# A change to a kernel

A Trainium2 kernel in raw Bass. Each change is traced through the code before it is run; then its result is given, and at the end why.

## The inputs

From the reference program:

~~~python
D_MODEL = 1024
BATCH = 1
SEQ = 2048
DEPTH = 1
DEC_BATCH = 8
DEC_SEQ = 8
PAST_LEN = 16384
PAGE_SIZE = 128
N_META = 16
HEAD_DIM = 64
ATT_HEADS = D_MODEL // HEAD_DIM
KV_HEADS = ATT_HEADS // 4
GQA_GROUP = ATT_HEADS // KV_HEADS
ATT_WIDTH = ATT_HEADS * HEAD_DIM
KV_WIDTH = KV_HEADS * HEAD_DIM
WINDOW = 128
ATT_SCALE = HEAD_DIM ** -0.5
ML_HEADS = 4
ML_WIDTH = D_MODEL
ML_DHEAD = ML_WIDTH // ML_HEADS
CHUNK = 128
ROPE_THETA = 10000.0
RMS_EPS = 1e-6
IN_WIDTHS = (ATT_WIDTH, KV_WIDTH, KV_WIDTH, ATT_WIDTH, ML_WIDTH, ML_WIDTH, ML_WIDTH, ML_WIDTH, ML_WIDTH, ML_HEADS, ML_HEADS, D_MODEL, D_MODEL)
N_IN = sum(IN_WIDTHS)
F_GATE_OFF = sum(IN_WIDTHS[:10])
kernel_name = "hybrid_swa_sink_mlstm_gated_merge_step"
_drawn_inputs = setup_inputs
def setup_inputs(seed: int = 0) -> dict:
    key = jax.random.key(seed)
    ks = jax.random.split(key, 20)
    f32 = jnp.float32
    x_prompt = jax.random.normal(ks[0], (BATCH, SEQ, D_MODEL), f32)
    x_sample = jax.random.normal(ks[1], (DEC_BATCH, DEC_SEQ, D_MODEL), f32)
    cache_win_k = jax.random.normal(ks[2], (DEPTH, DEC_BATCH, WINDOW, KV_HEADS, HEAD_DIM), f32)
    cache_win_v = jax.random.normal(ks[3], (DEPTH, DEC_BATCH, WINDOW, KV_HEADS, HEAD_DIM), f32)
    cache_meta_k = jax.random.normal(ks[4], (DEPTH, DEC_BATCH, N_META, KV_HEADS, HEAD_DIM), f32)
    cache_meta_v = jax.random.normal(ks[5], (DEPTH, DEC_BATCH, N_META, KV_HEADS, HEAD_DIM), f32)
    state_C = 0.05 * jax.random.normal(ks[6], (DEPTH, DEC_BATCH, ML_HEADS, ML_DHEAD, ML_DHEAD), f32)
    state_n = 0.1 * jnp.abs(jax.random.normal(ks[7], (DEPTH, DEC_BATCH, ML_HEADS, ML_DHEAD), f32))
    state_m = jax.random.normal(ks[8], (DEPTH, DEC_BATCH, ML_HEADS), f32)
    meta_tokens = jax.random.normal(ks[9], (N_META, D_MODEL), f32)
    g_pre = 1.0 + 0.05 * jax.random.normal(ks[10], (DEPTH, D_MODEL), f32)
    w_in = jax.random.normal(ks[11], (DEPTH, D_MODEL, N_IN), f32) * (D_MODEL ** -0.5)
    b_in = 0.02 * jax.random.normal(ks[12], (DEPTH, N_IN), f32)
    b_in = b_in.at[:, F_GATE_OFF:F_GATE_OFF + ML_HEADS].add(jnp.linspace(3.0, 6.0, ML_HEADS, dtype=f32))
    sinks = 0.5 * jax.random.normal(ks[13], (DEPTH, ATT_HEADS), f32)
    w_pa = jax.random.normal(ks[14], (DEPTH, ATT_WIDTH, D_MODEL), f32) * (ATT_WIDTH ** -0.5)
    w_pb = jax.random.normal(ks[15], (DEPTH, ML_WIDTH, D_MODEL), f32) * (ML_WIDTH ** -0.5)
    w_out = jax.random.normal(ks[16], (DEPTH, D_MODEL, D_MODEL), f32) * (D_MODEL ** -0.5)
    g_post = 1.0 + 0.05 * jax.random.normal(ks[17], (DEPTH, D_MODEL), f32)
    return {"x_prompt": x_prompt, "x_sample": x_sample,
            "cache_win_k": cache_win_k, "cache_win_v": cache_win_v,
            "cache_meta_k": cache_meta_k, "cache_meta_v": cache_meta_v,
            "state_C": state_C, "state_n": state_n, "state_m": state_m,
            "meta_tokens": meta_tokens, "g_pre": g_pre, "w_in": w_in, "b_in": b_in, "sinks": sinks,
            "w_pa": w_pa, "w_pb": w_pb, "w_out": w_out, "g_post": g_post}
def setup_inputs(seed=0):
    import zlib
    import numpy as np
    out = dict(_drawn_inputs(seed))
    spreads = {}
    factors = {'sinks': 8.0}
    for name, (base, spread) in spreads.items():
        noise = np.random.default_rng([zlib.crc32(name.encode()), seed]).standard_normal(out[name].shape)
        drawn = base * np.exp(spread * noise) if base else spread * noise
        out[name] = __import__('jax').numpy.asarray(drawn.astype(out[name].dtype))
    for name, factor in factors.items():
        out[name] = (out[name] * factor).astype(out[name].dtype)
    return out
~~~

## The kernel

This version passes the check below. Parts that the changes do not touch are left out, as marked.

~~~python
from contextlib import ExitStack
import numpy as np
import concourse.bass as bass
from concourse import mybir
F32 = mybir.dt.float32
F32R = mybir.dt.float32r
ACT = mybir.ActivationFunctionType
ALU = mybir.AluOpType
AX_X = mybir.AxisListType.X
P = 128
D = 1024
KT = D // P
SEQ = 2048
# ... lines 14 to 16 left out
S0 = 64
# ... lines 18 to 20 left out
KVH = 4
GRP = HEADS // KVH
HD = 64
HALF = HD // 2
MROWS = P // GRP
MH = 4
MD = 256
JD = MD // P
NPT = SEQ // P
NT = NPT + 1
# ... lines 31 to 37 left out
C_QM = C_ZA + HEADS * HD
C_KM = C_QM + D
C_VM = C_KM + D
C_OM = C_VM + D
C_ZM = C_OM + D
# ... lines 43 to 46 left out
W_COLS = 5 * MD
STG = 4
def mlstm_chunks(h):
    cols = [c + h * MD + j * P for c in (C_QM, C_KM, C_VM, C_OM, C_ZM) for j in range(MD // P)]
# ... lines 51 to 59 left out
    chunks, ml, at = [], [], []
# ... lines 61 to 75 left out
    last = np.where(r < NMETA, NMETA - 1, np.where(r < S0, r, S0 + DT * sample_of(r) + DT - 1))
# ... lines 77 to 113 left out
        for row in range(P):
# ... lines 115 to 149 left out
    slot = staged(k, c)
# ... lines 151 to 175 left out
def is_last(t):
    return isinstance(t, int) and t == NPT
# ... lines 178 to 181 left out
        def sb(name, shape):
            return ctx.enter_context(nc.sbuf_tensor(name, shape, F32))
        def pb(name):
            return ctx.enter_context(nc.psum_tensor(name, [P, 512], F32))
        def sem(name):
            return k.sem(name)
# ... lines 188 to 501 left out
def load_h(eng, k, n, u, tile, landed_before):
    if landed_before:
        eng.wait_ge(k.h_hi_ready, n - 1)
        eng.wait_ge(k.h_lo_ready, n - 1)
    src = k.h_t[tile] if isinstance(tile, int) else k.h_t[bass.ds(tile, 1)].rearrange("a p j n -> (a p) j n")
    eng.dma_start(k.h_raw[:, u], src).then_inc(k.h_in[u], 16)
# ... lines 508 to 522 left out
        last = nc.tensor.matmul(out, lo[:, j], k.w_hi[:, j, col:col + n], start=False, stop=(j == KT - 1))
# ... lines 524 to 527 left out
        def sb(name, shape, dt=F32):
            return ctx.enter_context(nc.sbuf_tensor(name, shape, dt))
        def pb(name):
            return ctx.enter_context(nc.psum_tensor(name, [P, 512], F32))
        def sem(name):
            return k.sem(name)
# ... lines 534 to 537 left out
        to = sb("ml_to", [P, MD])
# ... lines 539 to 559 left out
        proj_a, proj_b, proj_c = sem("proj_a"), sem("proj_b"), sem("proj_c")
# ... lines 561 to 570 left out
        bias_in = [sem("bias_in0"), sem("bias_in1")]
# ... lines 572 to 575 left out
        c_out, n_tr, n_row = sem("c_out"), sem("n_tr"), sem("n_row")
# ... lines 577 to 1010 left out
def attention(nc, k):
    BASE = MH * NT
# ... lines 1013 to 1015 left out
    with ExitStack() as ctx:
        def sb(name, shape, dt=F32):
            return ctx.enter_context(nc.sbuf_tensor("at_" + name, shape, dt))
        def pb(name):
            return ctx.enter_context(nc.psum_tensor("at_bank_" + name, [P, 512], F32))
        def sem(name):
            return k.sem("at_" + name)
# ... lines 1023 to 1077 left out
        proj_a, proj_b = sem("proj_a"), sem("proj_b")
        qkv_ready, z_ready, rab_ready, rot_ready, bias_in = (sem("qkv_ready"), sem("z_ready"), sem("rab_ready"),
# ... lines 1080 to 1089 left out
        waited, early_in = sem("waited"), sem("early_in")
# ... lines 1091 to 1100 left out
        def _(sp):
            def load_bias(a):
                for c, width, at in ((C_QA, W, QC), (C_KA, HD, KC), (C_VA, HD, VC), (C_ZA, W, ZC)):
                    src = k.b_in[0:1, c + a * width:c + (a + 1) * width]
# ... lines 1105 to 1121 left out
            def y_dram(a, t):
                if isinstance(t, int):
                    return k.y_t[t, :, JD * a:JD * (a + 1), :]
# ... lines 1125 to 1132 stand in the diff
                    load_bias(a + 1)
                if isinstance(t, int) and t == 0 and a + 1 < KVH:
                    for c in range(STG):
                        load_chunk(sp, k, k.AT[a] + 5 + c)
                if not is_first(m, 1):
                    prev = (a - 1, NPT) if isinstance(t, int) and t == 0 else (a, t - 1)
                    sp.wait_ge(yt_ready, m)
                    sp.dma_start(y_dram(*prev), yt[:, 1 - u]).then_inc(y_out[1 - u], 16)
# ... lines 1141 to 1148 stand in the diff
                        sp.dma_start(om[0, 0, :, a], kvo[0:NMETA, j]).then_inc(kv_out, 16)
                        for b in range(NB):
                            sp.dma_start(osm[0, b, WIN - DT:, a], kvo[S0 + DT * b:S0 + DT * (b + 1), j]).then_inc(kv_out, 16)
# ... lines 1152 to 1157 left out
            run_steps(sp, KVH, slot)
            sp.wait_ge(yt_ready, last_m + 1)
            sp.dma_start(y_dram(KVH - 1, NPT), yt[:, last_m % 2]).then_inc(y_out[last_m % 2], 16)
# ... lines 1161 to 1168 stand in the diff
            nc.gpsimd.memset(kt[:, :], 0.0).then_inc(setup, 1)
# ... lines 1170 to 1429 left out
        def _(pe):
# ... lines 1431 to 1511 left out
            def samples(a, m, u):
# ... lines 1513 to 1540 left out
                for i in range(2):
                    o = (p_t, p_o)[i]
                    cols = slice(i * HD, (i + 1) * HD)
                    pe.wait_ge(smp_act, c0 + 7 + i)
                    T.matmul(o[:, cols], spt[:, i, P:2 * P], vmeta[:, kc], start=True, stop=False, skip_group_check=True)
                    T.matmul(o[:, cols], spt[:, i, 2 * P:], vs[:, key_slot(a, m % 2), :], start=False, stop=False,
                             skip_group_check=True)
# ... lines 1548 to 1561 left out
LW = 512
KH = KT // 2
NA = 4
N_PASS = 5
GA, PA, GB, PB, OUT = range(N_PASS)
N_ITEM = 1 + NPT // 2
N_PAIR_ITEMS = N_ITEM - 1
N_SINGLE, N_PAIR = 4, 7
N_PROD = N_SINGLE + N_PAIR * N_PAIR_ITEMS
Q_ALL = N_PASS * N_PROD
# ... lines 1572 to 1609 stand in the diff
            return ctx.enter_context(nc.sbuf_tensor("tl_" + name, shape, dt))
        def pb(name):
# ... lines 1612 to 1618 stand in the diff
        u2 = sb("u2", [P, LW])
        p5 = sb("p5", [P, LW])
        p7 = sb("p7", [P, LW])
# ... lines 1622 to 1627 left out
        mt = bias[:, 0:D].rearrange("p (j n) -> p j n", n=P)
        gpost, junk = e[:, 2], e[:, 3]
        bank_x, bank_y, bank_z = [pb("x0"), pb("x1")], [pb("y0"), pb("y1")], [pb("z0"), pb("z1")]
        bank_t = [pb("t0"), pb("t1")]
        w_in = [sem(f"w_in{i}") for i in range(N_SLOT)]
        raw_in = [sem("raw_in0"), sem("raw_in1")]
        sums_ready, a_hi, a_lo, prod = sem("sums_ready"), sem("a_hi"), sem("a_lo"), sem("prod")
        t1_ready, u2_ready, u2b_ready = sem("t1_ready"), sem("u2_ready"), sem("u2b_ready")
        p5_ready, p7_ready, s5_ready = sem("p5_ready"), sem("p7_ready"), sem("s5_ready")
        c11_ready, c12_ready, c21_ready, c22_ready = sem("c11"), sem("c12"), sem("c21"), sem("c22")
        c_out = [sem("c_out0"), sem("c_out1")]
        e_in = [sem(f"e_in{i}") for i in range(4)]
# ... lines 1640 to 1646 stand in the diff
        def raw_block(g, row, half):
            return raw[g % 2][:, row, half * KH:(half + 1) * KH, :]
# ... lines 1649 to 1700 stand in the diff
            def load_bias(col):
# ... lines 1702 to 1708 stand in the diff
                        sp.dma_start(e[S0:P, 0], k.x_sample.rearrange("b t d -> (b t) d")).then_inc(e_in[0], 16)
                    else:
                        sp.dma_start(e[:, row], k.x_prompt[0, (t - 1) * P:t * P]).then_inc(e_in[row], 16)
                else:
                    sp.wait_ge(c_out[row], 16 * row_uses(STORING, g - N_ITEM, row))
                    sp.dma_start(e[:, row], (k.ga_t if s == PA else k.gb_t)[t]).then_inc(e_in[row], 16)
            def load_pa(g, row):
                if row_uses((PB,), g, row) > 1:
                    sp.wait_ge(merged[row], row_uses((PB,), g, row) - 1)
                sp.dma_start(e[:, 2 + row], k.pa_t[tile_rows(g)[row]]).then_inc(e_in[2 + row], 16)
            def store(g, row):
                s, t = g // N_ITEM, tile_rows(g)[row]
                if s in GATING:
# ... lines 1722 to 1757 stand in the diff
                    load_raw(g + 1)
# ... lines 1759 to 1766 stand in the diff
                if g is not None and g // N_ITEM in (PA, PB) and g % N_ITEM == 0:
                    load_e(g, 0)
# ... lines 1769 to 1775 stand in the diff
                    store(g, 0)
                g = begun(q - 2)
                if g is not None and g // N_ITEM == PB and g % N_ITEM:
                    load_pa(g, 0)
                g = ended(q - 2, 1)
# ... lines 1781 to 1787 stand in the diff
                    store(g, 0)
                g = ended(q - 4, 0)
# ... lines 1790 to 1803 stand in the diff
        def _(pool):
            G = nc.gpsimd
            def make_sums(g, which):
# ... lines 1807 to 1836 stand in the diff
            def finish(g, row):
                if g < 0 or row >= len(tile_rows(g)):
                    return
                s = g // N_ITEM
                if s == PB:
                    pool.wait_ge(scaled[row], row_uses(SCALING, g, row))
# ... lines 1843 to 1857 stand in the diff
                finish(g - 1, 0)
                if g + 1 < G_ALL:
                    make_sums(g + 1, 0)
                finish(g - 1, 1)
                if g + 1 < G_ALL:
                    make_sums(g + 1, 1)
                if g == G_ALL:
                    break
# ... lines 1866 to 1872 stand in the diff
                        pool.wait_ge(u2b_ready, m + 1 if s == GA else m + 1 - N_PAIR_ITEMS)
# ... lines 1874 to 1880 stand in the diff
                    G.tensor_tensor(c[:, 1, LW:D], p5[:, :], p7[:, :], ALU.add).then_inc(c22_ready, 1)
        @block.scalar
        def _(act):
            A = nc.scalar
            def split_operand(q):
                g, j = N_ITEM * place(q)[0] + place(q)[1], place(q)[2]
                if sum_count(g, j) is not None:
                    act.wait_ge(sums_ready, sum_count(g, j))
                else:
                    if g:
                        act.wait_ge(raw_in[g % 2], raw_count(g))
                if q >= NA:
                    act.wait_ge(prod, q - NA + 1)
                A.activation(a_part(q, 0), operand(g, j), ACT.Copy,
                             scale=-1.0 if negated(g, j) else 1.0).then_inc(a_hi, 1)
            def gate(g, row):
                if row == 0:
                    act.wait_ge(c11_ready, g + 1)
                    act.wait_ge(c12_ready, g + 1)
                else:
                    act.wait_ge(c21_ready, pairs_before(g) + 1)
# ... lines 1902 to 1908 stand in the diff
                else:
                    act.wait_ge(c21_ready, pairs_before(g) + 1)
                    act.wait_ge(c22_ready, pairs_before(g) + 1)
                if n == 1:
                    act.wait_ge(merged[1], N_PAIR_ITEMS)
# ... lines 1914 to 1922 left out
# ... lines 1923 to 1938 stand in the diff
                    s, i, j = place(q - 1)
# ... lines 1940 to 1963 stand in the diff
                    if g and row < len(tile_rows(g - 1)):
                        if (g - 1) // N_ITEM in GATING:
# ... lines 1966 to 1975 left out
        def _(dve):
            V = nc.vector
            def split_operand(q):
                g, j = N_ITEM * place(q)[0] + place(q)[1], place(q)[2]
                dve.wait_ge(a_hi, split_count(q + 1))
                hi = a_part(q, 0).bitcast(F32)
                if negated(g, j):
                    V.scalar_tensor_tensor(out=a_part(q, 1), in0=operand(g, j), scalar=-1.0, in1=hi,
                                           op0=ALU.mult, op1=ALU.subtract).then_inc(a_lo, 1)
                else:
                    V.tensor_tensor(a_part(q, 1), operand(g, j), hi, ALU.subtract).then_inc(a_lo, 1)
            def scale_row(g, row, cols):
                dve.wait_ge(e_in[row], 16 * row_uses(SCALING, g, row))
                V.scalar_tensor_tensor(out=c[:, row, cols], in0=e[:, row, cols], scalar=1.0, in1=c[:, row, cols],
# ... lines 1990 to 1998 stand in the diff
                    V.tensor_tensor(c[:, 0, cols], bank[:, :], bias[:, cols], ALU.add).then_inc(ready, 1)
                elif s == OUT:
                    V.tensor_copy(c[:, 0, cols], bank[:, :]).then_inc(ready, 1)
                else:
                    dve.wait_ge(e_in[0], 16 * row_uses(SCALING, g, 0))
                    V.scalar_tensor_tensor(out=c[:, 0, cols], in0=e[:, 0, cols], scalar=1.0, in1=bank[:, :],
                                           op0=ALU.add, op1=ALU.mult).then_inc(ready, 1)
                    if j == 3:
                        dve.wait_ge(c11_ready, g + 1)
                        dve.wait_ge(c12_ready, g + 1)
                        dve.sem_inc(scaled[0], 1)
            def evict_pair(g, j):
                s, par, m = g // N_ITEM, g % 2, pairs_before(g)
                if j == P1 and s in GATING:
                    if m:
                        dve.wait_ge(u2_ready, m)
                        dve.wait_ge(c12_ready, g)
                        dve.wait_ge(s5_ready, m)
                    V.tensor_tensor(t1[:, :], bank_x[par][:, :], bias[:, 0:LW], ALU.add).then_inc(t1_ready, 1)
                elif j == P6:
                    dve.wait_ge(t1_ready, m + 1)
                    if m:
                        dve.wait_ge(c21_ready, m)
                        dve.wait_ge(c12_ready, g)
# ... lines 2023 to 2034 left out
                elif j == P3:
# ... lines 2036 to 2039 left out
                    if s in (PA, PB):
                        dve.wait_ge(c11_ready, g + 1)
                        dve.wait_ge(c12_ready, g + 1)
                        scale_row(g, 0, slice(LW, D))
                elif j == P4:
# ... lines 2045 to 2051 stand in the diff
                if n == 1:
                    dve.wait_ge(gpost_in, 16)
                V.reciprocal(rstd[:, row:row + 1], sd[:, row:row + 1]).then_inc(rstd_ready, 1)
# ... lines 2055 to 2072 stand in the diff
                    dve.wait_ge(c21_ready, pairs_before(g - 1) + 1)
                    dve.wait_ge(c22_ready, pairs_before(g - 1) + 1)
                    scale_row(g - 1, 1, slice(0, D))
                for row in range(2):
                    g = begins(q - 1 - 2 * row)
                    if g and row < len(tile_rows(g - 1)) and (g - 1) // N_ITEM == OUT:
                        norm_row(g - 1, row)
        @block.tensor
# ... lines 2081 to 2111 stand in the diff
                    if j == P1 and g > 1:
# ... lines 2113 to 2119 stand in the diff
                    elif j == P7:
                        pe.wait_ge(u2_ready, m + 1)
                    elif j == P3:
                        pe.wait_ge(p5_ready, m + 1)
                    elif j == P4:
# ... lines 2125 to 2134 stand in the diff
                product(q)
# ... lines 2136 to 2139 left out
def hybrid_layer(nc, k):
    with ExitStack() as ctx:
        def sb(name, shape, dt=F32):
            return ctx.enter_context(nc.sbuf_tensor(name, shape, dt))
        def sem(name):
            return ctx.enter_context(nc.semaphore(name))
        k.sem = sem
        k.chunks, k.ML, k.AT = all_chunks()
        k.landed, slot_total = [], [0] * (2 * STG)
# ... lines 2149 to 2151 left out
        k.h_t = nc.dram_tensor("h_t", [NT, P, KT, P], F32).ap()
        k.y_t = nc.dram_tensor("y_t", [NT, P, 2 * KT, P], F32).ap()
        k.rows_t = nc.dram_tensor("rows_t", [MH * NT, 2, P], F32).ap()
# ... lines 2155 to 2157 left out
        k.m_t = nc.dram_tensor("m_t", [NT, P, KT, P], F32).ap()
        k.w_split = nc.dram_tensor("w_split", [N_PASS, N_PAIR, P, 2, KH, LW], F32).ap()
        k.weights = (k.w_in[:, C_GA:C_GA + D], k.w_pa, k.w_in[:, C_GB:C_GB + D], k.w_pb, k.w_out)
# ... lines 2161 to 2167 stand in the diff
        k.h_lo = k.a_all[:, 1].rearrange("p (u i) j n -> p u (i j) n", u=2)
# ... lines 2169 to 2171 left out
        k.h_in = [sem("h_in0"), sem("h_in1")]
# ... lines 2173 to 2181 left out
        def sb(name, shape, dt=F32):
            return ctx.enter_context(nc.sbuf_tensor(name, shape, dt))
# ... lines 2184 to 2198 left out
def mixers(nc, k):
    k.mixer_sems = []
    stage_sem = k.sem
    def mixer_sem(name):
        k.mixer_sems.append(nc.alloc_semaphore(name=name))
        return k.mixer_sems[-1]
    k.sem = mixer_sem
# ... lines 2206 to 2213 stand in the diff
    k.sem = stage_sem
# ... lines 2215 to 2230 left out
        self.w_in, self.w_pa, self.w_pb, self.w_out = ins["w_in"][0], ins["w_pa"][0], ins["w_pb"][0], ins["w_out"][0]
# ... lines 2232 to 2239 left out
        self.o_y_p, self.o_y_s, self.o_p_wk, self.o_p_wv, self.o_p_mk = (
            outs["y_p"], outs["y_s"], outs["p_wk"], outs["p_wv"], outs["p_mk"])
# ... lines 2242 to 2260 left out
~~~

## The check

Each version is built for the chip and then run in the instruction-level simulator with its race detector on. The run must end, and the outputs must be finite and agree with the reference within bounds. A version can fail by a data race, a semaphore race, a deadlock, NaN or inf, wrong values, a read of memory that it has not written, or a refusal by the build. The simulator fills memory that was never written with NaN and refuses most reads of bytes that still belong to an earlier tile. The race detector takes semaphore waits and drains, with what follows from them, as order. Queue order serves between TensorE's matmuls and transposes, except in the row-tile case below; on another engine it does not order a compute instruction's write after an earlier compute instruction's read, whatever the distance. It also counts as data races, when nothing orders them, two engines on one PSUM bank and 32-partition quadrant, reads included; two matmuls from different row tiles of one tiling mode into one bank and quadrant; and two Pool instructions in which different Q7 cores both read or both write the same 16 partitions, the cores being counted from each operand's start partition. A wait on an engine's compute instruction covers its earlier compute instructions. Most reads of SBUF or PSUM bytes last written under another tensor's name are refused, padding included.

## Change 1, to the kernel above

~~~diff
--- before.py
+++ after.py
@@ -1125,8 +1125,7 @@
                 return k.y_t[bass.ds(t, 1), :, JD * a:JD * (a + 1), :].rearrange("o p j n -> (o p) j n")
             def slot(a, t, m, u, half):
                 nxt = isinstance(t, int) and t >= NPT - 1
-                if not (is_last(t) and a == KVH - 1):
-                    load_h(sp, k, BASE + m + 2, u, t - (NPT - 1) if nxt else t + 2, True)
+                load_h(sp, k, BASE + m + 2, u, t - (NPT - 1) + (a + 1) // KVH if nxt else t + 2, True)
                 if isinstance(t, int) and t == 0 and a + 1 < KVH:
                     sp.wait_ge(z_ready, m + 1)
                     sp.wait_ge(qkv_ready, m + 1)
@@ -1141,8 +1140,15 @@
                 if isinstance(t, int) and t == 0 and a + 1 == KVH:
                     sp.wait_ge(k.w_lo_ready, len(k.chunks))
                     sp.wait_ge(k.w_hi_ready, len(k.chunks))
-                    for n in range(N_EARLY):
-                        sp.dma_start(k.w_early[:, n].bitcast(F32), k.w_split[0, NEED[n]]).then_inc(early_in, 16)
+                    sp.wait_ge(proj_a, m)
+                    sp.wait_ge(proj_b, m)
+                    for slot in range(4):
+                        load_block(sp, k, 0, slot, None, early_in)
+                if is_last(t) and a + 1 == KVH:
+                    sp.wait_ge(proj_a, m + 1)
+                    sp.wait_ge(proj_b, m + 1)
+                    for slot in range(4, N_PAIR):
+                        load_block(sp, k, 0, slot, None, early_in)
                 if isinstance(t, int) and t == 0:
                     sp.wait_ge(kvo_ready, 4 * a + 2)
                     for j, (om, osm) in enumerate(((k.o_p_mk, k.o_s_wk), (k.o_p_mv, k.o_s_wv))):
@@ -1161,8 +1167,9 @@
             for s in y_out:
                 sp.wait_ge(s, 16 * (last_m + 1) // 2)
             sp.wait_ge(kv_out, 16 * KVH * (2 * NB + 4))
-            sp.wait_ge(early_in, 16 * N_EARLY)
+            sp.wait_ge(early_in, 16 * (N_PAIR + 1))
             sp.wait_ge(k.h_lo_ready, (MH + KVH) * NT + 1)
+            sp.wait_ge(k.h_in[1], 16 * ((MH + KVH) * NT // 2 + 1))
         @block.gpsimd
         def _(pool):
             nc.gpsimd.memset(vs[:, :, :], 0.0).then_inc(setup, 1)
@@ -1572,38 +1579,74 @@
 G_ALL = N_PASS * N_ITEM
 B11, T1, T2, B21, T3, B22, T4 = range(7)
 PREP = (B11, T1, B21, T3, B22, T2, T4)
-NEED = (B11, B21, B22, T3, T1, T2, T4)
+FORMER = {T2: T1, B21: T2, T3: T4, B22: T3, T4: B22}
 N_SLOT = 9
-N_EARLY = 2
+RING = (0, 2, 3, 1)
+SPLIT_BEFORE = (0, 3)
 R11, R12, R21, R22 = range(4)
 RAW_OF = {B11: R11, T1: R11, T2: R11, B21: R21, T3: R12, B22: R22, T4: R21}
-SINGLE_SLOT = (B11, B21, B22, T3)
+SINGLE_SLOT = (T3, B22, B11, B21)
 P1, P5, P6, P2, P7, P3, P4 = range(7)
 STORING = (GA, PA, GB, OUT)
 SCALING = (PA, PB, OUT)
 GATING = (GA, GB)
 def place(q):
     s, j = q // N_PROD, q % N_PROD
-    if j < N_SINGLE:
-        return s, 0, j
-    return s, 1 + (j - N_SINGLE) // N_PAIR, (j - N_SINGLE) % N_PAIR
+    i = min(j // N_PAIR, N_PAIR_ITEMS)
+    return s, i, j - N_PAIR * i
 def first_product(g):
-    s, i = g // N_ITEM, g % N_ITEM
-    return s * N_PROD + (N_SINGLE + N_PAIR * (i - 1) if i else 0)
+    return g // N_ITEM * N_PROD + N_PAIR * (g % N_ITEM)
+def is_single(g):
+    return g % N_ITEM == N_PAIR_ITEMS
 def begins(q):
     if 0 <= q < Q_ALL:
         s, i, j = place(q)
         return N_ITEM * s + i if j == 0 else None
     return G_ALL if q == Q_ALL else None
 def pairs_before(g):
-    return g - (g + N_ITEM - 1) // N_ITEM
+    return g - g // N_ITEM
 def sums_before(g):
-    return 4 * pairs_before(g) + (g - pairs_before(g))
+    return 4 * pairs_before(g) + g // N_ITEM
 def tile_rows(g):
-    return (0,) if g % N_ITEM == 0 else (2 * (g % N_ITEM) - 1, 2 * (g % N_ITEM))
+    return (0,) if is_single(g) else (2 * (g % N_ITEM) + 1, 2 * (g % N_ITEM) + 2)
+def row_order(g, row):
+    return 2 * (g % N_ITEM) + row
 def row_uses(passes, g, row):
     s, i = g // N_ITEM, g % N_ITEM
-    return (N_ITEM - row) * passes.index(s) + i + 1 - row
+    return (N_ITEM - row) * passes.index(s) + i + 1
+def block_slots():
+    at, spare = [list(range(N_PAIR))], [N_PAIR, N_PAIR + 1]
+    for s in range(1, N_PASS):
+        old = at[-1]
+        at.append([old[FORMER[b]] if b in FORMER else spare[(B11, T1).index(b)] for b in range(N_PAIR)])
+        spare = [old[B11], old[B21]]
+    return at
+SLOT_AT = block_slots()
+def split_count(q):
+    return q - sum(q > p for p in SPLIT_BEFORE)
+def last_use(s, slot):
+    if slot in SINGLE_SLOT:
+        return first_product(N_ITEM * s + N_PAIR_ITEMS) + SINGLE_SLOT.index(slot) + 1
+    return first_product(N_ITEM * s + N_PAIR_ITEMS - 1) + slot + 1
+def freed_by(s, slot):
+    if slot in FORMER:
+        return last_use(s - 1, FORMER[slot])
+    return last_use(s - 2, (B11, B21)[(B11, T1).index(slot)]) if s > 1 else None
+def load_count(s, slot):
+    at = SLOT_AT[s][slot]
+    return (32 if at == 6 else 16) * sum(SLOT_AT[r].count(at) for r in range(1, s + 1))
+def load_block(eng, k, s, slot, w_rest, landed):
+    at = SLOT_AT[s][slot]
+    src = k.w_split[s, slot]
+    if at == 6:
+        for a in range(2):
+            eng.dma_start(k.w_all[:, a, :, 2 * LW:W_COLS].bitcast(F32),
+                          src[:, :, :, a * (LW // 2):(a + 1) * (LW // 2)].rearrange("p a t n -> p (a t) n")).then_inc(landed, 16)
+    elif 2 <= at < 6:
+        eng.dma_start(k.w_all[:, at % 2, :, (at // 2 - 1) * LW:(at // 2) * LW].bitcast(F32),
+                      src.rearrange("p a t n -> p (a t) n")).then_inc(landed, 16)
+    else:
+        eng.dma_start((k.w_early[:, at] if at < 2 else w_rest[:, at - 7]).bitcast(F32), src).then_inc(landed, 16)
 def tail(nc, k):
     with ExitStack() as ctx:
         def sb(name, shape, dt=F32):
@@ -1612,7 +1655,7 @@
             return ctx.enter_context(nc.psum_tensor("tl_bank_" + name, [P, 512], F32))
         def sem(name):
             return k.sem("tl_" + name)
-        w_rest = sb("w", [P, N_SLOT - N_EARLY, 2, KH, LW], F32R)
+        w_rest = sb("w", [P, 2, 2, KH, LW], F32R)
         raw = [k.h_raw, sb("raw", [P, 2, KT, P])]
         sums = sb("sums", [P, 4, KH, P])
         t1 = sb("t1", [P, LW])
@@ -1640,7 +1683,7 @@
         scaled = [sem("scaled0"), sem("scaled1")]
         tanh_ready = [sem("tanh0"), sem("tanh1")]
         merged = [sem("merged0"), sem("merged1")]
-        mt_tr, mt_ready, mt_out = sem("mt_tr"), sem("mt_ready"), sem("mt_out")
+        mt_tr, mt_ready, mt_out = sem("mt_tr"), sem("mt_ready"), [sem("mt_out0"), sem("mt_out1")]
         bias_in, db_ready, gpost_in, eps_set = sem("bias_in"), sem("db_ready"), sem("gpost_in"), sem("eps_set")
         ss_ready, sd_ready, rstd_ready, normed = sem("ss_ready"), sem("sd_ready"), sem("rstd_ready"), sem("normed")
         block = ctx.enter_context(nc.Block())
@@ -1649,52 +1692,49 @@
         def raw_count(g):
             return 16 * (g // 2 + g % 2)
         def a_part(q, part):
-            return k.a_all[:, part, q % NA]
-        def split_count(q):
-            return q - N_EARLY
-        def load_of(s, slot):
-            return N_PAIR * s + NEED.index(slot)
-        def w_slot(n):
-            p = n % N_SLOT
-            return k.w_early[:, p] if p < N_EARLY else w_rest[:, p - N_EARLY]
-        def load_count(n):
-            return 16 * (n // N_SLOT + (n % N_SLOT >= N_EARLY))
-        def freed_by(n):
-            s, slot = (n - N_SLOT) // N_PAIR, NEED[(n - N_SLOT) % N_PAIR]
-            return first_product(N_ITEM * (s + 1) - 1) + slot + 1
+            return k.a_all[:, part, RING[q % NA]]
+        def w_row(at, part, t):
+            if at < 2:
+                return k.w_early[:, at, part, t, :]
+            if at < 6:
+                return k.w_all[:, at % 2, KH * part + t, (at // 2 - 1) * LW:(at // 2) * LW]
+            if at == 6:
+                return k.w_all[:, :, KH * part + t, 2 * LW:W_COLS]
+            return w_rest[:, at - 7, part, t, :]
         def operand(g, j):
-            if g % N_ITEM == 0:
-                return (raw_block(g, 0, 0), raw_block(g, 0, 1), sums[:, 0], raw_block(g, 0, 0))[j]
+            if is_single(g):
+                return (raw_block(g, 0, 0), sums[:, 0], raw_block(g, 0, 0), raw_block(g, 0, 1))[j]
             return (raw_block(g, 0, 0), sums[:, 0], sums[:, 1], raw_block(g, 0, 1), sums[:, 2], sums[:, 3],
                     raw_block(g, 1, 1))[j]
         def sum_count(g, j):
-            if g % N_ITEM == 0:
-                return sums_before(g) + 1 if j == 2 else None
+            if is_single(g):
+                return sums_before(g) + 1 if j == 1 else None
             return sums_before(g) + 1 + (P5, P6, P7, P3).index(j) if j in (P5, P6, P7, P3) else None
         def negated(g, j):
-            return g % N_ITEM == 0 and j == 3
+            return is_single(g) and j == 0
         def row_before(g, row):
-            if row == 0:
-                return g - 1
-            return g - 1 if (g - 1) % N_ITEM else g - 2
+            return g - 2 if row == 1 and is_single(g - 1) else g - 1
         def c_free(eng, g, row):
             h = row_before(g, row)
-            if h < 0 or (row == 1 and h < 1):
+            if h < 0:
                 return
-            if h // N_ITEM in STORING:
+            if h // N_ITEM == OUT:
+                eng.wait_ge(scaled[row], row_uses(SCALING, h, row))
+            elif h // N_ITEM in STORING:
                 eng.wait_ge(c_out[row], 16 * row_uses(STORING, h, row))
             else:
-                eng.wait_ge(mt_tr, tile_rows(h)[row] + 1)
+                eng.wait_ge(mt_tr, row_order(h, row) + 1)
         @block.sync
         def _(sp):
-            def load_weights(n):
-                if n >= N_SLOT:
-                    sp.wait_ge(prod, freed_by(n))
-                sp.dma_start(w_slot(n).bitcast(F32), k.w_split[n // N_PAIR, NEED[n % N_PAIR]]).then_inc(w_in[n % N_SLOT], 16)
+            def load_weights(s, slot):
+                if freed_by(s, slot) is not None:
+                    sp.wait_ge(prod, freed_by(s, slot))
+                load_block(sp, k, s, slot, w_rest, w_in[SLOT_AT[s][slot]])
             def load_raw(g):
                 s, t, n = g // N_ITEM, tile_rows(g)[0], len(tile_rows(g))
                 if s == OUT:
-                    sp.wait_ge(mt_out, 16 * (t + n))
+                    sp.wait_ge(mt_out[0], 16 * (row_order(g, n - 1) + 1))
+                    sp.wait_ge(mt_out[1], 16 * (row_order(g, n - 1) + 1))
                 src = (k.h_t[t:t + n], k.y_t[t:t + n, :, 0:KT], k.h_t[t:t + n], k.y_t[t:t + n, :, KT:2 * KT],
                        k.m_t[t:t + n])[s]
                 sp.dma_start(raw[g % 2][:, 0:n], src.rearrange("a p j n -> p a j n")).then_inc(raw_in[g % 2], 16)
@@ -1702,7 +1742,9 @@
                 sp.dma_start(bias[:, 0:D], k.b_in[0:1, col:col + D].to_broadcast([P, D])).then_inc(bias_in, 16)
             def load_e(g, row):
                 s, t, n = g // N_ITEM, tile_rows(g)[row], row_uses(SCALING, g, row)
-                if n > 1:
+                if s == OUT and g % N_ITEM:
+                    sp.wait_ge(c_out[row], 16 * (row_uses(STORING, g, row) - 1))
+                elif n > 1:
                     sp.wait_ge(scaled[row], n - 1)
                 if s == OUT:
                     if t == 0:
@@ -1722,36 +1764,30 @@
                     sp.wait_ge(tanh_ready[row], row_uses(GATING, g, row))
                     sp.dma_start((k.ga_t if s == GA else k.gb_t)[t], c[:, row]).then_inc(c_out[row], 16)
                 elif s == PB:
-                    sp.wait_ge(mt_ready, 2 * (t + 1))
-                    sp.dma_start(k.m_t[t], mt).then_inc(mt_out, 16)
+                    for j in range(2):
+                        sp.wait_ge(mt_ready, 2 * row_order(g, row) + j + 1)
+                        sp.dma_start(k.m_t[t, :, j * KH:(j + 1) * KH], mt[:, j * KH:(j + 1) * KH]).then_inc(mt_out[j], 16)
                 else:
                     sp.wait_ge(scaled[row], row_uses(SCALING, g, row))
                     if s == PA:
                         sp.dma_start(k.pa_t[t], c[:, row]).then_inc(c_out[row], 16)
                     elif t == 0:
-                        sp.dma_start(k.o_y_s.rearrange("b t d -> (b t) d"), c[S0:P, row]).then_inc(c_out[row], 16)
+                        sp.dma_start(k.o_y_s.rearrange("b t d -> (b t) d"), e[S0:P, row]).then_inc(c_out[row], 16)
                     else:
-                        sp.dma_start(k.o_y_p[0, (t - 1) * P:t * P], c[:, row]).then_inc(c_out[row], 16)
+                        sp.dma_start(k.o_y_p[0, (t - 1) * P:t * P], e[:, row]).then_inc(c_out[row], 16)
             def begun(q):
                 g = begins(q)
                 return g if g is not None and 0 < g < G_ALL else None
             def ended(q, row):
                 g = begins(q)
                 return g - 1 if g and row < len(tile_rows(g - 1)) else None
-            load_weights(2)
             load_raw(1)
-            for n in range(3, N_PAIR):
-                load_weights(n)
             load_bias(C_GA)
             for q in range(Q_ALL + 8):
-                if q == first_product(3):
-                    load_weights(N_PAIR)
-                    load_weights(N_PAIR + 1)
-                for n in range(N_SLOT, N_PAIR * N_PASS):
-                    if q == freed_by(n) + (n % N_PAIR < 2) * 21 and n % N_PAIR != N_PAIR - 1:
-                        load_weights(n)
-                    if q == freed_by(n) + 10 and n % N_PAIR == N_PAIR - 1:
-                        load_weights(n)
+                for s in range(1, N_PASS):
+                    for slot in range(N_PAIR):
+                        if q == (freed_by(s, slot) if slot in FORMER else first_product(N_ITEM * (s - 1) + 2)):
+                            load_weights(s, slot)
                 g = begun(q + 3)
                 if g is not None and g + 1 < G_ALL:
                     sp.wait_ge(a_lo, split_count(first_product(g)))
@@ -1759,8 +1795,10 @@
                 if q == first_product(N_ITEM * PA + 1):
                     sp.wait_ge(c21_ready, N_PAIR_ITEMS)
                     sp.wait_ge(u2b_ready, N_PAIR_ITEMS)
+                    sp.wait_ge(c11_ready, N_ITEM)
+                    sp.wait_ge(c12_ready, N_ITEM)
                     load_bias(C_GB)
-                if q == first_product(N_ITEM * OUT + 1):
+                if q == first_product(N_ITEM * OUT) + 2:
                     sp.wait_ge(merged[0], N_ITEM)
                     sp.dma_start(gpost, k.g_post.to_broadcast([P, D])).then_inc(gpost_in, 16)
                 g = begun(q + 6)
@@ -1769,7 +1807,7 @@
                     if g // N_ITEM == PB:
                         load_pa(g, 0)
                 g = begun(q)
-                if g is not None and g // N_ITEM in SCALING and (g % N_ITEM or g // N_ITEM == OUT):
+                if g is not None and (g // N_ITEM in (PA, PB) and g % N_ITEM or g == N_ITEM * OUT):
                     load_e(g, 0)
                 g = ended(q - 1, 0)
                 if g is not None and g // N_ITEM in (GA, PA, GB):
@@ -1781,7 +1819,7 @@
                 if g is not None and g // N_ITEM in (GA, PA, GB):
                     store(g, 1)
                 g = begun(q - 2)
-                if g is not None and g // N_ITEM in SCALING and g % N_ITEM:
+                if g is not None and not is_single(g) and (g // N_ITEM in (PA, PB) or g == N_ITEM * OUT):
                     load_e(g, 1)
                 g = ended(q - 3, 0)
                 if g is not None and g // N_ITEM == OUT:
@@ -1790,14 +1828,20 @@
                 if g is not None and g // N_ITEM == PB:
                     store(g, 0)
                 g = begun(q - 4)
-                if g is not None and g // N_ITEM == PB and g % N_ITEM:
+                if g is not None and g // N_ITEM == PB and not is_single(g):
                     load_pa(g, 1)
+                g = begun(q - 5)
+                if g is not None and g > N_ITEM * OUT:
+                    load_e(g, 0)
                 g = ended(q - 5, 1)
                 if g is not None and g // N_ITEM == OUT:
                     store(g, 1)
                 g = ended(q - 6, 1)
                 if g is not None and g // N_ITEM == PB:
                     store(g, 1)
+                g = begun(q - 7)
+                if g is not None and g > N_ITEM * OUT and not is_single(g):
+                    load_e(g, 1)
             sp.wait_ge(c_out[0], 16 * N_ITEM * len(STORING))
             sp.wait_ge(c_out[1], 16 * N_PAIR_ITEMS * len(STORING))
         @block.gpsimd
@@ -1807,30 +1851,30 @@
                 n = sums_before(g)
                 if g:
                     pool.wait_ge(raw_in[g % 2], raw_count(g))
-                if g % N_ITEM == 0:
+                if is_single(g):
                     if which == 0:
-                        if g:
-                            pool.wait_ge(a_lo, split_count(first_product(g - 1) + P5 + 1))
+                        pool.wait_ge(a_lo, split_count(first_product(g - 1) + P5 + 1))
                         G.tensor_tensor(sums[:, 0], raw_block(g, 0, 0), raw_block(g, 0, 1),
                                         ALU.add).then_inc(sums_ready, 1)
                     return
-                before = first_product(g - 1)
+                before, pair_before = first_product(g - 1), g > 0 and not is_single(g - 1)
                 if which == 0:
-                    pool.wait_ge(a_lo, split_count(before + (P5 if (g - 1) % N_ITEM else 2) + 1))
+                    if g:
+                        pool.wait_ge(a_lo, split_count(before + (P5 if pair_before else 1) + 1))
                     G.tensor_tensor(sums[:, 0], raw_block(g, 1, 0), raw_block(g, 1, 1),
                                     ALU.add).then_inc(sums_ready, 1)
                     pool.wait_ge(sums_ready, n + 1)
-                    if (g - 1) % N_ITEM:
+                    if pair_before:
                         pool.wait_ge(a_lo, split_count(before + P6 + 1))
                     G.tensor_tensor(sums[:, 1], sums[:, 0], raw_block(g, 0, 0),
                                     ALU.subtract).then_inc(sums_ready, 1)
                 else:
-                    if (g - 1) % N_ITEM:
+                    if pair_before:
                         pool.wait_ge(a_lo, split_count(before + P7 + 1))
                     G.tensor_tensor(sums[:, 2], raw_block(g, 0, 0), raw_block(g, 1, 0),
                                     ALU.subtract).then_inc(sums_ready, 1)
                     pool.wait_ge(sums_ready, n + 2)
-                    if (g - 1) % N_ITEM:
+                    if pair_before:
                         pool.wait_ge(a_lo, split_count(before + P3 + 1))
                     G.tensor_tensor(sums[:, 3], raw_block(g, 0, 1), sums[:, 1],
                                     ALU.subtract).then_inc(sums_ready, 1)
@@ -1843,15 +1887,16 @@
                     pool.wait_ge(e_in[2 + row], 16 * row_uses((PB,), g, row))
                     G.tensor_tensor(c[:, row], c[:, row], e[:, 2 + row], ALU.add).then_inc(merged[row], 1)
                 elif s == OUT:
-                    pool.wait_ge(normed, 2 * (g - N_ITEM * OUT) + row + (g == N_ITEM * OUT))
+                    pool.wait_ge(normed, row_order(g, row) + 1)
                     pool.wait_ge(e_in[row], 16 * row_uses(SCALING, g, row))
-                    G.tensor_tensor(c[:, row], c[:, row], e[:, row], ALU.add).then_inc(scaled[row], 1)
+                    G.tensor_tensor(e[:, row], c[:, row], e[:, row], ALU.add).then_inc(scaled[row], 1)
             def make_db(n):
                 pool.wait_ge(bias_in, 16 * n)
                 G.tensor_tensor(db, bias[:, LW:D], bias[:, 0:LW], ALU.subtract).then_inc(db_ready, 1)
                 pool.wait_ge(db_ready, n)
             G.memset(eps, EPS).then_inc(eps_set, 1)
             make_sums(0, 0)
+            make_sums(0, 1)
             make_db(1)
             for g in range(G_ALL + 1):
                 s, i = g // N_ITEM, g % N_ITEM
@@ -1866,7 +1911,7 @@
                 if (s, i) == (PA, 3):
                     make_db(2)
                 m = pairs_before(g)
-                if i:
+                if not is_single(g):
                     pool.wait_ge(u2_ready, m + 1)
                     if s in GATING:
                         G.tensor_tensor(t1[:, :], u2[:, :], db, ALU.add).then_inc(u2b_ready, 1)
@@ -1874,7 +1919,7 @@
                     pool.wait_ge(p5_ready, m + 1)
                     G.tensor_tensor(p5[:, :], p5[:, :], t1[:, :] if s in GATING else u2[:, :],
                                     ALU.add).then_inc(s5_ready, 1)
-                if i:
+                if not is_single(g):
                     pool.wait_ge(s5_ready, m + 1)
                     pool.wait_ge(p7_ready, m + 1)
                     c_free(pool, g, 1)
@@ -1902,7 +1947,7 @@
                     act.wait_ge(c22_ready, pairs_before(g) + 1)
                 A.activation(c[:, row], c[:, row], ACT.Tanh, scale=0.5).then_inc(tanh_ready[row], 1)
             def mean_square(g, row):
-                n = 2 * (g - N_ITEM * OUT) + row + (g == N_ITEM * OUT)
+                n = row_order(g, row) + 1
                 if row == 0:
                     act.wait_ge(c11_ready, g + 1)
                     act.wait_ge(c12_ready, g + 1)
@@ -1923,16 +1968,19 @@
                 A.activation(sd[:, row:row + 1], ss[:, row:row + 1], ACT.Sqrt, bias=eps,
                              scale=1.0 / D).then_inc(sd_ready, 1)
             def evict_mt(g, row):
-                t = tile_rows(g)[row]
-                act.wait_ge(mt_tr, t + 1)
-                if t == 0:
+                n = row_order(g, row)
+                act.wait_ge(mt_tr, n + 1)
+                if n == 0:
                     act.wait_ge(c21_ready, pairs_before(N_ITEM * PB))
+                    act.wait_ge(c11_ready, N_ITEM * PB)
+                    act.wait_ge(c12_ready, N_ITEM * PB)
                     act.wait_ge(u2b_ready, 2 * N_PAIR_ITEMS)
-                else:
-                    act.wait_ge(mt_out, 16 * t)
                 for j in range(2):
+                    if n:
+                        act.wait_ge(mt_out[j], 16 * n)
                     A.activation(mt[:, j * KH:(j + 1) * KH, :], bank_t[j][:, :].rearrange("p (j n) -> p j n", n=P),
                                  ACT.Copy, scale=0.5).then_inc(mt_ready, 1)
+            split_operand(1)
             split_operand(2)
             for q in range(Q_ALL + 6):
                 if 0 < q <= Q_ALL:
@@ -1940,24 +1988,26 @@
                     g = N_ITEM * s + i
                     m = pairs_before(g)
                     par = g % 2
-                    if i and j == P1 and s not in GATING:
+                    if is_single(g):
+                        pass
+                    elif j == P1 and s not in GATING:
                         act.wait_ge(prod, q)
                         if m:
                             act.wait_ge(u2_ready, m)
                             act.wait_ge(c12_ready, g)
                             act.wait_ge(s5_ready, m)
                         A.activation(t1[:, :], bank_x[par][:, :], ACT.Copy).then_inc(t1_ready, 1)
-                    elif i and j == P5:
+                    elif j == P5:
                         act.wait_ge(prod, q)
                         if m:
                             act.wait_ge(c22_ready, m)
                         A.activation(p5[:, :], bank_z[par][:, :], ACT.Copy).then_inc(p5_ready, 1)
-                    elif i and j == P7:
+                    elif j == P7:
                         act.wait_ge(prod, q)
                         if m:
                             act.wait_ge(c22_ready, m)
                         A.activation(p7[:, :], bank_y[par][:, :], ACT.Copy).then_inc(p7_ready, 1)
-                if q + 3 < Q_ALL:
+                if q + 3 < Q_ALL and q + 3 not in SPLIT_BEFORE:
                     split_operand(q + 3)
                 for row in range(2):
                     g = begins(q - row)
@@ -1990,9 +2040,9 @@
                                        op0=ALU.add, op1=ALU.mult).then_inc(scaled[row], 1)
             def evict_single(g, j):
                 s, par = g // N_ITEM, g % 2
-                bank = (bank_x if j == 1 else bank_z)[par]
-                ready = c11_ready if j == 1 else c12_ready
-                cols = slice(0, LW) if j == 1 else slice(LW, D)
+                bank = (bank_x if j == 3 else bank_z)[par]
+                ready = c11_ready if j == 3 else c12_ready
+                cols = slice(0, LW) if j == 3 else slice(LW, D)
                 c_free(dve, g, 0)
                 if s in GATING:
                     dve.wait_ge(bias_in, 16 if s == GA else 32)
@@ -2045,7 +2095,7 @@
                     c_free(dve, g, 1)
                     V.tensor_tensor(c[:, 1, 0:LW], bank_y[par][:, :], u2[:, :], ALU.add).then_inc(c21_ready, 1)
             def norm_row(g, row):
-                n = 2 * (g - N_ITEM * OUT) + row + (g == N_ITEM * OUT)
+                n = row_order(g, row) + 1
                 dve.wait_ge(sd_ready, n)
                 if n > 2:
                     dve.wait_ge(normed, n - 2)
@@ -2055,18 +2105,19 @@
                 dve.wait_ge(rstd_ready, n)
                 V.scalar_tensor_tensor(out=c[:, row], in0=c[:, row], scalar=rstd[:, row:row + 1], in1=gpost,
                                        op0=ALU.mult, op1=ALU.mult).then_inc(normed, 1)
+            split_operand(1)
             split_operand(2)
             for q in range(Q_ALL + 6):
                 if 0 < q <= Q_ALL:
                     s, i, j = place(q - 1)
                     g = N_ITEM * s + i
-                    if i or j in (1, 3):
+                    if not is_single(g) or j in (1, 3):
                         dve.wait_ge(prod, q)
-                        if i:
+                        if is_single(g):
+                            evict_single(g, j)
+                        else:
                             evict_pair(g, j)
-                        else:
-                            evict_single(g, j)
-                if q + 3 < Q_ALL:
+                if q + 3 < Q_ALL and q + 3 not in SPLIT_BEFORE:
                     split_operand(q + 3)
                 g = begins(q - 1)
                 if g and len(tile_rows(g - 1)) == 2 and (g - 1) // N_ITEM in (PA, PB):
@@ -2081,31 +2132,31 @@
         def _(pe):
             T = nc.tensor
             def transposes(g, row):
-                t = tile_rows(g)[row]
                 pe.wait_ge(merged[row], row_uses((PB,), g, row))
-                if t:
-                    pe.wait_ge(mt_ready, 2 * t)
+                if row_order(g, row):
+                    pe.wait_ge(mt_ready, 2 * row_order(g, row))
                 for j in range(KT):
                     last = T.transpose(bank_t[j // KH][:, (j % KH) * P:(j % KH + 1) * P], c[:, row, j * P:(j + 1) * P],
                                        k.ident[:, :])
                 last.then_inc(mt_tr, 1)
+            def bank_of(bank, at):
+                return bank[:, :].rearrange("p (c n) -> p c n", c=2) if at == 6 else bank[:, :]
             def product(q):
                 s, i, j = place(q)
                 g = N_ITEM * s + i
                 par, m = g % 2, pairs_before(g)
-                slot = j if i else SINGLE_SLOT[j]
-                n = load_of(s, slot)
-                if i < 2 and n >= N_EARLY:
-                    pe.wait_ge(w_in[n % N_SLOT], load_count(n))
-                if q >= N_EARLY:
+                slot = SINGLE_SLOT[j] if is_single(g) else j
+                at = SLOT_AT[s][slot]
+                if i == 0 and s:
+                    pe.wait_ge(w_in[at], load_count(s, slot))
+                if q not in SPLIT_BEFORE:
                     pe.wait_ge(a_lo, split_count(q + 1))
-                w = w_slot(n)
-                if i == 0:
-                    bank, fresh = (bank_x if j < 2 else bank_z)[par], j in (0, 2)
-                    if g > 1 and j == 0:
+                if is_single(g):
+                    bank, fresh = (bank_z if j < 2 else bank_x)[par], j in (0, 2)
+                    if j == 0:
+                        pe.wait_ge(c12_ready, g - 1)
+                    if j == 2:
                         pe.wait_ge(c11_ready, g - 1)
-                    if g > 1 and j == 2:
-                        pe.wait_ge(c12_ready, g - 1)
                 else:
                     bank = {P1: bank_x, P2: bank_x, P5: bank_z, P3: bank_z, P6: bank_y, P7: bank_y, P4: bank_y}[j][par]
                     fresh = j in (P1, P5, P6, P7)
@@ -2113,7 +2164,7 @@
                         pe.wait_ge(c11_ready, g - 1)
                     elif j == P5 and g > 1:
                         pe.wait_ge(c12_ready, g - 1)
-                    elif j == P6 and pairs_before(g - 1) > 0:
+                    elif j == P6 and g > 0 and pairs_before(g - 1) > 0:
                         pe.wait_ge(c21_ready, pairs_before(g - 1))
                     elif j == P2:
                         pe.wait_ge(t1_ready, m + 1)
@@ -2125,10 +2176,10 @@
                         pe.wait_ge(p7_ready, m + 1)
                 for t in range(KH):
                     hi, lo = a_part(q, 0)[:, t, :], a_part(q, 1)[:, t, :]
-                    T.matmul(bank[:, :], hi, w[:, 0, t, :], start=fresh and t == 0, stop=False,
+                    T.matmul(bank_of(bank, at), hi, w_row(at, 0, t), start=fresh and t == 0, stop=False,
                              skip_group_check=True)
-                    T.matmul(bank[:, :], hi, w[:, 1, t, :], start=False, stop=False, skip_group_check=True)
-                    last = T.matmul(bank[:, :], lo, w[:, 0, t, :], start=False, stop=t == KH - 1,
+                    T.matmul(bank_of(bank, at), hi, w_row(at, 1, t), start=False, stop=False, skip_group_check=True)
+                    last = T.matmul(bank_of(bank, at), lo, w_row(at, 0, t), start=False, stop=t == KH - 1,
                                     skip_group_check=True)
                 last.then_inc(prod, 1)
             for q in range(Q_ALL):
@@ -2161,7 +2212,9 @@
         k.ident = sb("ident", [P, P])
         with nc.sbuf_tensor("stage", [P, STG, KT, P], F32) as k.stage, nc.sbuf_tensor("prep_raw", [P, 4, LW], F32) as k.prep_raw:
             pass
-        k.w_early = sb("w_early", [P, N_EARLY, 2, KH, LW], F32R)
+        k.w_early = sb("w_early", [P, 2, 2, KH, LW], F32R)
+        k.w_all = sb("w_all", [P, 2, KT, W_COLS], F32R)
+        k.w_hi, k.w_lo = k.w_all[:, 0], k.w_all[:, 1]
         k.h_raw = sb("h_raw", [P, 2, KT, P])
         k.a_all = sb("a_all", [P, 2, NA, KH, P], F32R)
         k.h_hi = k.a_all[:, 0].rearrange("p (u i) j n -> p u (i j) n", u=2)
@@ -2206,8 +2259,6 @@
     with ExitStack() as ctx:
         def sb(name, shape, dt=F32):
             return ctx.enter_context(nc.sbuf_tensor(name, shape, dt))
-        k.w_hi = sb("w_hi", [P, KT, W_COLS], F32R)
-        k.w_lo = sb("w_lo", [P, KT, W_COLS], F32R)
         k.ones = sb("ones", [P, P])
         scan_and_mlstm(nc, k)
         attention(nc, k)
~~~

### Trace

1. Hunks in order.
 - Attention `slot`: `load_h` is now unconditional. Early loads use `load_block` into `k.w_early` and `k.w_all`, on semaphore `early_in`.
 - Attention end: `early_in` target 16*(N_PAIR+1), plus a wait on `k.h_in[1]`.
 - Tables: `FORMER`, `RING`, `SPLIT_BEFORE`, `SINGLE_SLOT`, the `place` family, `block_slots`, `load_block`.
 - Tail: `w_rest` shrinks to 2 slots and `mt_out` becomes two semaphores. The single item moves to the end of each pass, and OUT results land in `e`.
 - Pool, Activation, Vector and TensorE loops are reindexed for that order.
 - `k.w_all` moves to the outer scope.

2. Slot table. s=0 is [0..6], spare [7,8]. B11=0, T1=1, T2=2, B21=3, T3=4, B22=5, T4=6.
 For s=1: B11 takes 7, T1 takes 8, T2 takes old[T1]=1, B21 takes old[T2]=2, T3 takes old[T4]=6, B22 takes old[T3]=4, T4 takes old[B22]=5. The list is [7,8,1,2,6,4,5], spare [0,3]. All nine positions are distinct.
 For s=2: [0,3,8,1,5,6,4], spare [7,2]. For s=3: [7,2,3,8,4,5,6], spare [0,1]. For s=4: [0,1,2,3,6,4,5]. Each is a set of distinct positions.

3. Early loads. At t == 0 of the last head, slots 0..3 go to `w_early` 0 and 1, and to `w_all` at=2 (a=0, columns 0:512) and at=3 (a=1, columns 0:512). At `is_last`, at=4, 5 use columns 512:1024 and at=6 uses 1024:1280 of both parts. `W_COLS` = 5*256 = 1280, so the last range is 256 wide, matching LW//2.
 Increments: 6 blocks of 16 plus 32 = 128 = 16*(7+1). The target agrees.
 Does the local `for slot in range(4)` shadow the function `slot`? The assignment is inside `def slot(a, t, m, u, half)`, where it is a local; `run_steps(sp, KVH, slot)` reads the outer name. No clash.

4. Are the attention weights in columns 0:512 dead at t == 0 of head 3? Weights for head a sit at chunks `k.AT[a]`; `load_chunk(... k.AT[a] + 5 + c)` shows five chunks per head, each 128 columns, so 640 columns per head: 2*640 = 1280. By parity head 3 may use columns 640:1280 or 0:640. The ML heads use ten chunks of 128, the full 1280, and with heads alternating over the two halves head 0 takes one and head 3 the opposite one. The deciding column assignment lies in omitted lines. The change places only at=2,3 (0:512) early, and waits `proj_a` >= m and `proj_b` >= m, which cover all items before m, i.e. head 2's last. Four blocks at t == 0, the rest at last, match head 3 on columns 640:1280. At=4 (512:1024) is held until `proj_a >= m + 1` at the last tile. Preparation reads of `w_hi` for `w_lo` are ended by `k.w_lo_ready` and `k.w_hi_ready` at `len(k.chunks)`, and those waits precede on the same queue.

5. Is `k.w_split[0, slot]` written before head 3's t == 0? The former loads read blocks 0 and B21; now four, later seven. The DRAM writes are in omitted lines, as is their completion. `PREP` order is unchanged: B11, T1, B21, T3, B22, T2, T4. Where T2 (slot 2) is finished is not printed. The former tail loaded the others with no wait after the attention block, so they had been written by its end. Nothing printed shows a failure here.

6. `load_h` for the last tile. BASE+m+2 with m = 67: the tile is 16-15+(3+1)//3... `(a + 1) // KVH` at a=3 is 1, so t = 16 gives 16-15+1 = 2 and t = 15 gives 0+1 = 1.
 Raw rows thus receive tile 1 (t=15, m=66, u=0) and tile 2 (m=67, u=1). Tail item 0 uses `tile_rows` = (1, 2). They match `raw[0]` = `k.h_raw`.
 `raw_count(0)` = 0, and readers skip waiting for g=0. The h_in counts: with (MH+KVH)*NT = 136 items, each parity has 68, plus one extra each = 69; the wait 16*(136//2+1) = 16*69 covers `h_in[1]`.
 Is `h_in[0]` covered? Its extra load (tile 1) is issued at m=66, index 136. Former code already loaded tile 0 there and split it in attention's extra work, as `k.h_lo_ready` >= 136+1 shows: the split of h for index 136 waited on `h_in[0]`. That wait therefore covers row 0.

7. The preliminary split. Attention splits tile 1 into `a_all` u=0, that is buffers 0 and 1: k-halves 0 and 1 of raw row 0. In tail item 0 the operands are P1: row 0 half 0, P5: sums0, P6: sums1, P2 (j=3): row 0 half 1.
 `RING` = (0,2,3,1): q=0 uses 0, q=3 uses 1. `SPLIT_BEFORE` = (0,3). Both agree, and neither is negated.
 q=1 and q=2 are split into buffers 2 and 3 (u=1). The u=1 split last held item 135, read by attention's products, which are over.

8. `split_count`: q - #(p<q). split_count(2)=1 for q=1; q=2: split_count(3)=2; q=4: split_count(5)=3. Actual splits run 1,2 then q+3 from q=0: 3 skipped, 4, 5. Counts 1,2,3 agree.
 On Activation, `if q >= NA: wait prod q-NA+1`. q=4 takes buffer 0 after prod 1; q=7 takes buffer 1 after product 3 is done, prod 4. Correct.
 Sums release: `make_sums` for g+1 waits `a_lo` through P5, and so on. Activation's operand reads precede the matching Vector split through `a_hi`, so `a_lo` covers both.

9. Raw release. At `begun(q + 3)` g>0 waits `a_lo` split_count(first_product(g)), then loads g+1 into the buffer of g-1. Do Pool reads of raw for g-1 end? Every sum was split, so yes. `load_raw(1)` writes the tail's own `raw`. raw_count(1)=16, raw_count(2)=16 on `raw_in[0]`: g=2 is its first load. Good.

10. Weight reloads. `freed_by(1, T2)` = last_use(0, T1): T1=1 is not in `SINGLE_SLOT`, so first_product(7)+1+1 = 51. FORMER for T3 is T4, freed at 49+6+1 = 56. B22 waits last_use(0,T3) = 56+0+1 = 57, T4 waits B22: 58, B21 waits T2: 52.
 B11 (7) and T1 (8) have no wait in s=1. In s=2, B11 goes into old B11's slot: last_use(0,0)=56+2+1=59, and T1 into B21's: 60. P1 of pass 1 starts at q=60; w at 7 is loaded from q=14.
 Is the DMA count matched? at=6 in s=1: 32*1, two DMAs of 16. Semaphores differ per position and reuse waits for matmuls that waited for the prior load. TensorE waits at `i == 0 and s`, covering all seven slots before the single item. For s=0 the block end waits `early_in`.

11. Sync loop order: could sp block at iteration q on a product needing a later sp instruction? Iteration 57 waits `prod` 57, single product q=56 with raw g=8. `load_raw(8)` was issued when begun(q+3)=7, i.e. q=46. Raw 9 is issued at q=53: wait `a_lo` for 56. Fine.
 In the OUT pass raw g=36 is loaded when begun(q+3)=35, the PB single item, i.e. 53 into PB. s=OUT needs `mt_out` >= 16*2: rows 0 and 1 of PB item 0, stored at ended q-4, q-6. Issued early. g=37: when g=36 begins, needs row_order 3: available. The last, g=44, is loaded at begun 43 and needs row_order(44,0)=16, count 17; PB's single stored at q=240+4, long before.

12. `e` in OUT. `load_e(g,0)` for g=36 at begun q; waits scaled[0] >= n-1 with n = 9*2+0+1 = 19, so 18: PA and PB complete. The PB single's scaled arrives when its eviction finishes, no sp dependency beyond loads and stores issued before. Its own e load came at begun(q+6).
 For g>36, load at q-5 waits c_out[0] >= 16*(row_uses(STORING)-1). STORING index of OUT is 3: 27+i+1-1 = 27+i. Stored OUT row 0 of item i-1 is the (27+i)th, issued at ended(q-3,0), before q-5. Row 1: store at q-5, load at q-7. Good.
 The single's load also happens at begun(q+6) only for `g // N_ITEM in (PA, PB) and g % N_ITEM == 0`?

13. That line is printed as unchanged context: `if g is not None and g // N_ITEM in (PA, PB) and g % N_ITEM == 0: load_e(g, 0)`. With g % 9 == 0 this is now item 0, a pair. The begun(q) branch takes `g % N_ITEM` nonzero, including the single 8. So items 0 load early and the rest at begin; each once. Step 12's premise is corrected: the single's e loads at begun(q).
 For PA item 0 (g=9), q=54: scaled[0] has n=1, no wait. `e` is free in GA. For PB item 0 (g=27) issued six steps before q=180: n=9*1+0+1=10, waits scaled[0]>=9, long past; `load_pa` first use, n=1, no wait; `pa_t` stores are two passes earlier. `ga_t[t]` of GA item 0 likewise.
 For PA single, c_out ordering: does e load of `ga_t` follow the store's completion? A direct wait is printed in `load_e`, on `c_out[row]` at 16 * row_uses(STORING, g - N_ITEM, row); besides, c_free for later items waits c_out of earlier ones: for GA single row 0, evict of PA item 0 waits it, and the load for the single comes later, through scaled.

14. `mt` aliases `bias[:, 0:D]`. Its first writer in PB waits c21, c11, c12 >= 27 and u2b >= 16, covering GB readers. `make_db(2)` reads are behind u2b. Pool's db is in order. `load_bias(C_GB)` likewise gains c11, c12 >= 9.
 `gpost` is e[:,2], loaded after merged[0] >= 9; the wait sits at q=first_product(36)+2, with PB single merged by finish(35). Its pa load is at begun(q) or q-2, earlier. The `junk` e[:,3] writer waits merged[1] >= 8.

15. `c_free` in OUT waits scaled[row] for h in OUT: Pool reads c, writes e, increments scaled. Row 1 after a single uses g-2: g=9 row 1 → h=7. For PB: mt_tr >= row_order+1.
 Deadlock check: Pool's c22 for g waits c_free(g,1) on finish(g-1,1), earlier in the Pool loop. Vector's evictions wait scaled of g-1 while norm_row(g-1,0) runs at q-1 and row 1 at q-3 after the product's eviction. c12 for g is written at P3, c11 at P2 (j=3). Eviction of product j is at iteration j+1; norm row 0 at 1, row 1 at 3. P2 needs row 0 only, at 4; P4 needs row 1 at 7. Pool order: finish(g-1) precedes the waits on g. No cycle.

16. Bank reuse. Single products 0, 1 are z, 2, 3 x; guards c12 and c11 >= g-1. y is untouched. P6's guard for g after a single: pairs_before(g-1) counts pairs through g-2; the same-parity y user is at most g-2. Evict on `j in (1,3)`. The single: T3*half0 negated + B22*sum → columns 512:1024; B11, B21 → columns 0:512. `operand` order matches the former one with its last two products moved to the front and swapped. P6's first use at g=0 needs nothing.
 at=6: `bank_of` gives [P,2,256], weights [P,2,256] stepping from part 0 to part 1 within one partition, 512 columns. The moving operand is legal and the half-split of the source matches.

17. Space: added outside are `w_all`, 2*8*1280*4 = 81920 bytes, removed from `w_rest` 5 slots of 16384 = 81920. The tail total is unchanged; the mixers' total too.

18. `mt_ready` in the PB store waits 2*n+j+1; the split halves use separate `mt_out` semaphores, each awaited before the next increment's write. Row order in `load_pa` and `transposes` is monotone.

19. Weighing. No fault is established. The riskiest new access is the early DMA into `k.w_all` columns 0:512 under head 3, closed by `sp.wait_ge(proj_a, m)` and `sp.wait_ge(proj_b, m)` if head 3's weights lie in 640:1280, which unprinted lines decide. Next is `w_split` readiness. The forecast is a pass.

Verdict before the run: it passes the check (chance of passing: 77 in 100).

### Result

The version failed with a data race.

~~~text
RaceCondition: Single-core race (core 0)
READ(tl_bias) without proper synchronization with prior op WRITE(tl_bias) that updates tl_bias_in to 16, but this READ only waited on tl_bias_in >= 0 since its last clear or decrement (68 increments before that are not counted). The prior op is SDMA packets on HWDGE queue of SP (qSPDynamicHW) engines 0,1,2,3,4,5,6,7,8,9,10,11,12,13,14,15 (#803 on engine 0).
Prior Instruction I-14162 :  SP DMACopy out=[dt.float32@tl_bias_set:[[1536, 128], [1, 1024]]] in=[dt.float32@b_in_in_set+7688:[[0, 128], [1, 1024]]] queue=qSPDynamicHW mode=Copy oob_is_err=True cce_op=AluOpType.bypass single_packet=False ant_dge_precooked=True  update:S[tl_bias_in]+=16
Current Instruction I-17188 : DVE TensorTensor wait:S[tl_prod]>=1 out=[dt.float32@tl_t1_set:[[512, 128], [1, 512]]] in=[dt.float32@tl_bank_x0_set:[[512, 128], [1, 512]], dt.float32@tl_bias_set:[[1536, 128], [1, 512]]] op=AluOpType.add  update:S[tl_t1_ready]++1
~~~

## Trying a fix

The message pairs SP's `load_bias(C_GA)`, which raises `tl_bias_in` to 16, with Vector's `TensorTensor` that waits `tl_prod` at 1 and writes `tl_t1`. That is P1 of item 0 in `evict_pair`, reading `bias[:, 0:LW]`. In that branch the other waits stand under `if m`, and none names `bias_in`. Vector's only printed bias wait is in `evict_single`. Formerly the single item opened each pass, so that wait preceded every pair. The new `place` puts eight pairs first, `is_single` being true only at `g % N_ITEM == N_PAIR_ITEMS`, so seven product blocks per pair now run ahead of it. GB has the same slip: its first pair must see 32, for `load_bias(C_GB)`. The pair's P1 branch has to supply both counts, as the first bias reader in either pass; Pool's `make_db` already waits for its own.

~~~diff
--- before.py
+++ after.py
@@ -2065,4 +2065,5 @@
                         dve.wait_ge(c12_ready, g)
                         dve.wait_ge(s5_ready, m)
+                    dve.wait_ge(bias_in, 16 if s == GA else 32)
                     V.tensor_tensor(t1[:, :], bank_x[par][:, :], bias[:, 0:LW], ALU.add).then_inc(t1_ready, 1)
                 elif j == P6:
~~~

The 16 orders GA's first read after its load, and the 32 does so for GB; later Vector reads of bias follow these waits. SP issues the first load after `load_raw(1)` without a product wait. The second waits on GA's `c11_ready`, `c12_ready`, `c21_ready` and `u2b_ready`, all complete before GB, so no cycle appears. No space is added. A fault hidden behind this early stop, in reindexed passes or left-out lines, is the main risk. Chance of passing: 78 in 100.

The patched version passed the check.

The run confirms that the missing `bias_in` wait was the fault; the patched version was not run on a chip. The wait cures it and gives up no part of the change. "GB has the same slip" and "has to supply both counts" are false: GB's first pair waits `s5_ready` >= 16, which Pool reaches only after `make_db(2)` has waited for 32, so only the 16 is needed.

## Why change 1 failed

A read of bytes that a DMA fills must be ordered after the DMA's completion, here shown by its full count and here reached through a wait on the reading engine or a chain that leads back to one. Before the change item 0 was the single, whose `evict_single` made Vector wait on `bias_in` before any pair.

A chip could be harmed too: the Trainium skill's DMA page says only the full 16 means that all data landed, and product 0 does not depend on this DMA. Stale bias in `t1` would spread through the sums of the first pair.

The trace in hindsight. Step 14 took up `bias` but asked only whether the later writers, `mt` and `load_bias(C_GB)`, came after the old readers. It never asked who makes the first read wait for `load_bias(C_GA)`. Step 16 went through evictions, quoted `j in (1,3)`, and looked only at banks and operand order.

With `is_single(g)` first true at g = 8, `evict_single` first runs after q = 56. Pool's `make_db(1)` does wait on `bias_in`, but it stands after `make_sums(0, 0)`, whose two sums are all that Vector's splits before P1 depend on from Pool, so its wait orders nothing for P1 of item 0.

Step 15's check of cycles was no substitute for this one. The numbers in steps 2, 8 and 10 recount correctly. Step 6 writes `(3+1)//3` where `KVH` is 4, with the same value 1, and step 14's 27 holds for `c11_ready` and `c12_ready` only, since `c21_ready` is awaited at `pairs_before(27)` = 24; neither slip bears on the fault. Step 19's "No fault is established" does not hold.

To carry over. When items are reordered so that a different branch runs first, list the one-time DMA waits in the branch that used to run first, and check that each engine's new first reader is ordered after the same load, by its own wait or by a chain of waits, with first-trip guards such as `if m:` taken as skipped.
